# A change to a kernel

A Trainium2 kernel in raw Bass. Each change is traced through the code before it is run; then its result is given, and at the end why.

## The inputs

From the reference program:

~~~python
D_MODEL = 1024
BATCH = 1
SEQ = 512
DEPTH = 2
GRID_W = 64
CTX_LEN = 256
ROPE_THETA = 10000.0
EPS = 1e-6
NEG_INF = -1e30
Q_BLOCK = 128
D_FF = 4 * D_MODEL
MLA_HEADS = 8
MLA_NOPE = 64
MLA_ROPE = 32
MLA_V = 64
MLA_Q_RANK = 256
MLA_KV_RANK = 128
MLA_SCALE = (MLA_NOPE + MLA_ROPE) ** -0.5
DIFF_HEADS = 4
DIFF_HD = 64
DIFF_SCALE = DIFF_HD ** -0.5
GQA_HEADS = 8
GQA_KV_HEADS = 2
GQA_GROUP = GQA_HEADS // GQA_KV_HEADS
GQA_HD = 64
NA_HEADS = 8
NA_HD = 64
NA_WIN_ROWS = 8
NA_WIN_COLS = 16
NA_COL_CHUNK = 16
NA_COL_BAND = NA_COL_CHUNK + NA_WIN_COLS
HEAD_SCALE = GQA_HD ** -0.5
EVEN_SPLITS = (MLA_Q_RANK, MLA_KV_RANK, MLA_ROPE,
               DIFF_HEADS * 2 * DIFF_HD, DIFF_HEADS * 2 * DIFF_HD, DIFF_HEADS * 2 * DIFF_HD)
EVEN_IN = sum(EVEN_SPLITS)
EVEN_MIX = MLA_HEADS * MLA_V + DIFF_HEADS * 2 * DIFF_HD
ODD_IN = sum(ODD_SPLITS)
ODD_MIX = GQA_HEADS * GQA_HD + NA_HEADS * NA_HD
kernel_name = 'hybrid_flow_backbone'
_drawn_inputs = setup_inputs
def setup_inputs(seed: int = 0) -> dict:
    key = jax.random.key(seed)
    ks = jax.random.split(key, 22)
    n_even, n_odd = (DEPTH + 1) // 2, DEPTH // 2
    f32 = jnp.float32
    nrm = lambda k, shape: jax.random.normal(k, shape, f32)
    lin = lambda k, shape, fan_in: nrm(k, shape) * fan_in ** -0.5
    gain = lambda k, shape: 1.0 + 0.02 * nrm(k, shape)
    return {
        'x': nrm(ks[0], (BATCH, SEQ, D_MODEL)),
        'c': nrm(ks[1], (BATCH, D_MODEL)),
        'ctx': nrm(ks[2], (BATCH, CTX_LEN, D_MODEL)),
        'c_ctx': nrm(ks[3], (D_MODEL,)),
        'w_ada': lin(ks[4], (DEPTH, D_MODEL, 6 * D_MODEL), D_MODEL),
        'b_ada': 0.01 * nrm(ks[5], (DEPTH, 6 * D_MODEL)),
        'norm_g': gain(ks[6], (DEPTH, 4, D_MODEL)),
        'w_ff1': lin(ks[7], (DEPTH, D_MODEL, D_FF), D_MODEL),
        'w_ff2': lin(ks[8], (DEPTH, D_FF, D_MODEL), D_FF),
        'w_in_even': lin(ks[9], (n_even, D_MODEL, EVEN_IN), D_MODEL),
        'w_out_even': lin(ks[10], (n_even, EVEN_MIX, D_MODEL), EVEN_MIX),
        'mla_q_norm': gain(ks[11], (n_even, MLA_Q_RANK)),
        'mla_w_uq': lin(ks[12], (n_even, MLA_Q_RANK, MLA_HEADS * (MLA_NOPE + MLA_ROPE)), MLA_Q_RANK),
        'mla_kv_norm': gain(ks[13], (n_even, MLA_KV_RANK)),
        'mla_w_ukv': lin(ks[14], (n_even, MLA_KV_RANK, MLA_HEADS * (MLA_NOPE + MLA_V)), MLA_KV_RANK),
        'diff_lambda': 0.1 * nrm(ks[15], (n_even, 4, DIFF_HD)),
        'diff_subln': gain(ks[16], (n_even, 2 * DIFF_HD)),
        'w_in_odd': lin(ks[17], (n_odd, D_MODEL, ODD_IN), D_MODEL),
        'w_out_odd': lin(ks[18], (n_odd, ODD_MIX, D_MODEL), ODD_MIX),
        'gqa_qk_norm': gain(ks[19], (n_odd, 2, GQA_HD)),
        'na_rpb': 0.1 * nrm(ks[20], (n_odd, NA_HEADS, 2 * NA_WIN_ROWS - 1, 2 * NA_WIN_COLS - 1)),
    }
def setup_inputs(seed=0):
    import zlib
    import numpy as np
    out = dict(_drawn_inputs(seed))
    spreads = {}
    factors = {'b_ada': 2.724,
     'mla_q_norm': 8.0,
     'mla_kv_norm': 8.0,
     'diff_subln': 18.868,
     'gqa_qk_norm': 8.0,
     'na_rpb': 8.0}
    for name, (base, spread) in spreads.items():
        noise = np.random.default_rng([zlib.crc32(name.encode()), seed]).standard_normal(out[name].shape)
        drawn = base * np.exp(spread * noise) if base else spread * noise
        out[name] = __import__('jax').numpy.asarray(drawn.astype(out[name].dtype))
    for name, factor in factors.items():
        out[name] = (out[name] * factor).astype(out[name].dtype)
    return out
~~~

## The kernel

This version passes the check below. Parts that the changes do not touch are left out, as marked.

~~~python
from contextlib import ExitStack
import numpy as np
import concourse.bass as bass
from concourse import mybir
F32 = mybir.dt.float32
F32R = mybir.dt.float32r
BF16 = mybir.dt.bfloat16
I32 = mybir.dt.int32
ALU = mybir.AluOpType
ACT = mybir.ActivationFunctionType
AX = mybir.AxisListType
P = 128
D = 1024
KT = D // P
SEQ, CTX = 512, 256
TOK = SEQ + CTX
NT, NTL = TOK // P, SEQ // P
DFF = 4 * D
GRID_W, ROWS = 64, 8
EPS = 1e-6
UW = 256
UE = KT * UW
MLA_H, NOPE, ROPE, QH = 8, 64, 32, 96
MLA_SCALE = float(QH) ** -0.5
HEAD_SCALE = 0.125
LAM_INIT = 0.8 - 0.6
CHUNKS, CC, BAND = 4, 16, 32
# ... lines 28 to 30 left out
ODD_KINDS = ["gq", "gq", "gkv", "nq", "nq", "nk", "nk", "nv", "nv"]
FF_CHUNKS = DFF // (2 * UW)
C_G, C_B, C_C, C_QG, C_KG, C_SUB, C_END = 0, 64, 160, 176, 178, 179, 180
K_ID, K_ONE, K_END = 0, 128, 256
# ... lines 35 to 41 left out
def side_jobs():
    jobs, unit = [], 8
    for kind, h, t in attention_steps(0):
        here = []
        if kind == "mla" and h + 1 < MLA_H and t < 4:
            here.append(("head", h + 1, t))
        elif unit < 48:
# ... lines 49 to 57 stand in the diff
    steps = [attention_steps(0), attention_steps(1)]
# ... lines 59 to 70 stand in the diff
    loads += [("bias", na_bias[j].rearrange("p h k -> p (h k)")) for j in range(CHUNKS)]
# ... lines 72 to 74 left out
    with ExitStack() as stack:
        sem = lambda name: stack.enter_context(nc.semaphore(name))
        at = [1152]
        def place(name, shape, dt, offset=None):
            size = int(np.prod(shape[1:])) * (2 if dt == BF16 else 4)
            if offset is None:
                offset = at[0]
                at[0] += (size + 31) // 32 * 32
            return nc.alloc_sbuf_tensor_at(name, shape, dt, offset=offset)
        KB = 1024
# ... lines 85 to 91 stand in the diff
        B = at[0]
        xn = place("xn", [P, NT, D], F32)
# ... lines 94 to 99 stand in the diff
        cqT = place("cqT", [P, 2, TOK], F32, B)
        qrT = place("qrT", [P, 2, TOK], F32, B + 6 * KB)
        stage = place("stage", [P, 2, NT, UW], F32, B + 12 * KB)
        qslot = place("qslot", [P, 2, TOK], F32, B + 12 * KB)
# ... lines 104 to 119 stand in the diff
        tmp = place("tmp", [P, 4, 512], F32, S2)
# ... lines 121 to 123 left out
        nvc = place("nvc", [P, 2, 512], F32, S2 + 6 * KB)
        junk = place("junk", [P, D], BF16, S2 + 8 * KB)
# ... lines 126 to 131 stand in the diff
        tabs = place("tabs", [P, NTL, T_END], F32)
        colv = place("colv", [P, C_END], F32)
        rowv = place("rowv", [P, 384], F32)
        mods = place("mods", [P, 96, 2], F32)
# ... lines 136 to 141 stand in the diff
        neglam = place("neglam", [P, 1], F32)
# ... lines 143 to 151 left out
        rinv = place("rinv", [P, 4], F32)
        assert at[0] <= 229344, at[0]
        ident = kons[:, K_ID:K_ID + P]
        ones = kons[:, K_ONE:K_ONE + P]
# ... lines 156 to 161 stand in the diff
        s_band = sem("band_values_moved")
        s_out = sem("out_stored")
        s_job = sem("side_job_done")
# ... lines 165 to 167 left out
        s_f2 = sem("down_done")
        s_s = sem("scores_done")
        s_t = sem("probs_transposed")
        s_pv = sem("values_done")
        s_hi = sem("weights_hi_done")
        s_jobf = sem("side_job_copied")
        s_tga = sem("even_group_copied")
        s_gf = sem("product_copied")
# ... lines 176 to 182 left out
        s_lo = sem("weights_lo_done")
        s_tgd = sem("odd_group_copied")
        s_tlo = sem("activations_lo_done")
        s_xn = sem("normed")
# ... lines 187 to 190 left out
        s_mx = sem("max_done")
        s_pc = sem("diff_probs_combined")
# ... lines 193 to 199 left out
        s_silu = sem("silu_ready")
        s_zero = sem("accumulator_zeroed")
# ... lines 202 to 230 left out
        for u, kind in enumerate(ODD_KINDS):
# ... lines 232 to 245 left out
        def wait_groups_before(eng, n):
            wait_group_copied(eng, n - 1)
            wait_group_copied(eng, n - 2)
        def span(s):
# ... lines 250 to 256 stand in the diff
        G_IN0 = 0
# ... lines 258 to 260 left out
        G_IN1 = G_OUT0 + 4 * NT
        in1_tiles = [NTL if k in ("gq", "nq") else NT for k in ODD_KINDS]
# ... lines 263 to 281 stand in the diff
        for here in jobs:
# ... lines 283 to 288 left out
        RES = {"00": 0, "01": 6, "10": 12, "11": 16}
# ... lines 290 to 293 left out
        for tag, layer in (("gate00", 0), ("gate01", 0), ("gate10", 1), ("gate11", 1)):
# ... lines 295 to 299 left out
        def step_info(layer, i):
            kind, hd, t = steps[layer][i]
            tcol = slice(P * t, P * t + P)
            keys = [(0, SEQ), (SEQ, TOK)] if (layer == 1 or t < NTL) else [(SEQ, TOK)]
# ... lines 304 to 329 stand in the diff
            sp.dma_start(colv[:, :], cols).then_inc(s_small, 16)
# ... lines 331 to 348 stand in the diff
                if unit_before is not None:
                    sp.wait_ge(s_lo, unit_before + 1)
# ... lines 351 to 354 left out
                else:
                    src = w_ff2[layer].rearrange("(c k p) n -> c p k n", p=P, k=4)[
                        bass.ds(chunk, 1), :, :, 512 * half:512 * half + 512].rearrange("c p k n -> p (c k) n")
# ... lines 358 to 365 stand in the diff
                            src = stage[src_p:src_p + BAND, u % 2, i // 2:i // 2 + 3:2, :]
                            dst = nvb[BAND * i:BAND * i + BAND, j, :, UW * (u - 7):UW * (u - 7) + UW]
                            sp.dma_start(dst, src).then_inc(s_band, 16)
            def straight(r0, r1):
                for r in range(r0, r1):
# ... lines 371 to 378 stand in the diff
                    sp.dma_start(dst, src).then_inc(s_raw[r % 2], 16)
            def ff(layer, r0, w0):
# ... lines 381 to 388 left out
                with sp.Fori(0, 6) as i:
                    pair(i + 1, i * 4)
# ... lines 391 to 397 stand in the diff
            for t in range(NTL):
                sp.wait_ge(s_res, RES["11"] + t + 1)
# ... lines 400 to 406 stand in the diff
# ... lines 407 to 429 left out
            def side_job(job):
# ... lines 431 to 445 stand in the diff
                    if t < 2:
                        for k in range(2):
                            last = pe.matmul(bank(7, n, NOPE), wuq[:, k, QH * a:QH * a + NOPE], cqT[:, k, span(s)],
                                             start=(k == 0), stop=(k == 1))
                    else:
                        last = pe.matmul(bank(7, n, NOPE), wukv[:, P * a:P * a + NOPE], ckvT[:, span(s)],
                                         start=True, stop=True)
                last.then_inc(s_job, 1)
            def attention(layer):
                def scores(i):
                    sc, _, _ = step_info(layer, i)
                    kind, hd, t = steps[layer][i]
                    if kind == "mla" and t == 0:
# ... lines 459 to 465 stand in the diff
                        for kk in ks:
# ... lines 467 to 470 left out
                        last.then_inc(s_s, 1)
# ... lines 472 to 478 stand in the diff
# ... lines 479 to 483 left out
# ... lines 484 to 490 stand in the diff
                    _, vals, _ = step_info(layer, i)
# ... lines 492 to 531 left out
            def ff(layer, w0):
# ... lines 533 to 578 left out
                with pe.Fori(0, 3) as i:
                    for p in range(2):
                        hidden(p, w0 + 6 + 4 * p, i * 8, f1_base + 8 + 4 * p, i * 8)
                        down(1 - p, w0 + 8 + 4 * p, i * 8, f1_base + 8 + 4 * p, i * 8,
# ... lines 583 to 591 stand in the diff
# ... lines 592 to 668 left out
        def group_out(name):
# ... lines 670 to 689 left out
            if tag == "in0":
                if u == 0:
                    return cqT[:, f, cols_], colv[:, C_QG + f:C_QG + f + 1], None
                if u == 1:
# ... lines 694 to 710 stand in the diff
            src = bank(4 + n % 4, size, dst.shape[0])
            if len(dst.shape) > 2 and name[0] == "out1":
                src = src.rearrange("p (j r c) -> p j r c", j=CHUNKS, r=ROWS)
# ... lines 714 to 723 stand in the diff
# ... lines 724 to 742 left out
        def _(act):
# ... lines 744 to 754 stand in the diff
                        act.wait_ge(*before(i))
# ... lines 756 to 759 left out
            def copy_group(name):
# ... lines 761 to 763 left out
# ... lines 764 to 770 stand in the diff
                else:
                    ins = act.activation(dst, src, ACT.Copy)
                ins.then_inc(s_tga, 1)
            def split_groups(tag):
                lst = norm_list(tag)
                hi, _ = split_target(tag)
                for j in range(len(lst) + 1):
# ... lines 778 to 783 left out
                    if j >= 1:
# ... lines 785 to 788 left out
                        act.activation(hi[:, k, span(s)], tmp[:, n % 4, 0:width], ACT.Copy).then_inc(s_thi, 1)
            def side_copy(job):
# ... lines 791 to 799 stand in the diff
                    dst = (qslot if t < 2 else kslot)[0:NOPE, a % 2, span(s)]
                    act.activation(dst, bank(7, n, NOPE), ACT.Copy,
                                   scale=MLA_SCALE if t < 2 else 1.0).then_inc(s_jobf, 1)
            def input_projection(layer, w0, g):
# ... lines 804 to 810 stand in the diff
                    for t in range(NT if layer == 0 else in1_tiles[u]):
# ... lines 812 to 840 left out
            def attention(layer):
# ... lines 842 to 848 stand in the diff
# ... lines 849 to 853 left out
                    act.activation(pT[:, T % 2, half:len(vals), :].rearrange("p a b -> p (a b)"),
                                   bank(5, P * n), ACT.Copy).then_inc(s_ptb, 1)
                n = len(steps[layer])
                for i in range(n + 1):
# ... lines 858 to 864 stand in the diff
                                j = owner[s - 4]
# ... lines 866 to 878 stand in the diff
# ... lines 879 to 932 left out
# ... lines 933 to 942 stand in the diff
# ... lines 943 to 952 left out
# ... lines 953 to 959 stand in the diff
# ... lines 960 to 979 left out
# ... lines 980 to 985 stand in the diff
            posts = [0]
            def link(ins):
                vc[0] += 1
# ... lines 989 to 997 stand in the diff
# ... lines 998 to 1005 left out
            def copy_group(name):
# ... lines 1007 to 1009 left out
# ... lines 1010 to 1016 stand in the diff
# ... lines 1017 to 1034 left out
            def normalize(tag, layer_tiles):
                for b in range(layer_tiles // 2):
                    dve.wait_ge(s_sq, SQ[tag] + 2 * b + 2)
                    rsqrt_chain(8 + 2 * b, 2, D)
                    for t in (2 * b, 2 * b + 1):
# ... lines 1040 to 1046 stand in the diff
                for b in range(nt // 2):
# ... lines 1048 to 1054 left out
            def gate_diagonals(tag, layer, sub):
                for s in streams[layer]:
                    for half in range(2):
# ... lines 1058 to 1062 left out
                        dve.tensor_tensor(diag[:, :, :], ident.unsqueeze(1).broadcast_to([P, 4, P]),
# ... lines 1064 to 1069 stand in the diff
            def gain(layer, i):
# ... lines 1071 to 1142 left out
            def input_projection(layer, w0):
# ... lines 1144 to 1150 stand in the diff
                            copy_group((f"in{layer}", u - 1) + fs)
# ... lines 1152 to 1155 left out
            def attention(layer):
                def maxima(i):
# ... lines 1158 to 1164 stand in the diff
                        if kind == "na":
# ... lines 1166 to 1169 left out
                        dve.tensor_reduce(nmax[:, s % 4:s % 4 + 1], src, AX.X, ALU.max,
# ... lines 1171 to 1184 stand in the diff
                    dve.wait_ge(s_t, T + 1)
# ... lines 1186 to 1188 left out
                    dve.tensor_copy(pT[:, T % 2, 0:half, :].rearrange("p a b -> p (a b)"),
                                    bank(4, P * half)).then_inc(s_pta, 1)
                def output(i):
# ... lines 1192 to 1202 stand in the diff
                        dve.tensor_scalar(dst, src, rinv[:, s % 4:s % 4 + 1], None, ALU.mult).then_inc(s_oe, 1)
                n = len(steps[layer])
                for i in range(n + 2):
                    if i < n:
# ... lines 1207 to 1213 stand in the diff
                    if 1 <= i <= n:
# ... lines 1215 to 1220 stand in the diff
            def output_projection(layer, w0):
                for u in range(4):
                    split_lo(w0 + u + 1)
            def ff(layer):
# ... lines 1225 to 1269 left out
                    split_lo(W_IN1)
# ... lines 1271 to 1277 stand in the diff
            dve.wait_ge(s_ac, 1)
            link(dve.tensor_scalar(sexp[:, :], sexp[:, :], 1.0, None, ALU.add))
# ... lines 1280 to 1295 stand in the diff
# ... lines 1296 to 1316 left out
            for t in range(NT):
                o4 = otok[:, t, 512:1024].rearrange("p (b c) -> p b c", c=P)
# ... lines 1319 to 1325 stand in the diff
                link(scale_columns(layer, sub))
# ... lines 1327 to 1356 left out
    row, col = (t // GRID_W).astype(np.float32), (t % GRID_W).astype(np.float32)
# ... lines 1358 to 1375 left out
        cols_ = np.clip(kcol[None, :] - qcol[:, None] + 15, 0, 30)
        for hd in range(8):
            out[j, :, hd, :][seen] = rpb[hd][rows_, cols_][seen]
    return out
def kernel(**inputs):
# ... lines 1381 to 1398 left out
    for name, v in arrays.items():
        v = np.ascontiguousarray(v)
        feeds[f"in_{name}"] = v
        args.append(nc.dram_tensor(f"in_{name}", v.shape, mybir.dt.from_np(v.dtype), kind="ExternalInput").ap())
    args.append(nc.dram_tensor("out_h", (1, SEQ, D), F32, kind="ExternalOutput").ap())
    build(nc, *args)
    return run(nc, [feeds], core_ids=[0]).results[0]["out_h"]
~~~

## The check

Each version is built for the chip and then run in the instruction-level simulator with its race detector on. The run must end, and the outputs must be finite and agree with the reference within bounds. A version can fail by a data race, a semaphore race, a deadlock, NaN or inf, wrong values, a read of memory that it has not written, or a refusal by the build. The simulator fills memory that was never written with NaN and refuses most reads of bytes that still belong to an earlier tile. The race detector takes semaphore waits and drains, with what follows from them, as order. Queue order serves between TensorE's matmuls and transposes, except in the row-tile case below; on another engine it does not order a compute instruction's write after an earlier compute instruction's read, whatever the distance. It also counts as data races, when nothing orders them, two engines on one PSUM bank and 32-partition quadrant, reads included; two matmuls from different row tiles of one tiling mode into one bank and quadrant; and two Pool instructions in which different Q7 cores both read or both write the same 16 partitions, the cores being counted from each operand's start partition. A wait on an engine's compute instruction covers its earlier compute instructions. Most reads of SBUF or PSUM bytes last written under another tensor's name are refused, padding included.

## Change 1, to the kernel above

~~~diff
--- before.py
+++ after.py
@@ -49,9 +49,8 @@
             here.append(("ada", unit, 0))
             unit += 1
         jobs.append(here)
-    while unit < 48:
-        jobs[-1].append(("ada", unit, 0))
-        unit += 1
+    jobs[-1].append(("flush", 47, 0))
+    assert unit == 48
     return jobs
 def build(nc, x, ctx, cols, rows, consts, tables, na_bias, w_ada, w_ff1, w_ff2, w_in_even,
           w_out_even, w_uq, w_ukv, w_in_odd, w_out_odd, out):
@@ -59,12 +58,11 @@
     jobs = side_jobs()
     def win(w, c0):
         return w.rearrange("(k p) n -> p k n", p=P)[:, :, c0:c0 + UW]
-    loads = [("ada", win(w_ada[0], UW * a)) for a in range(8)]
+    loads = [("s", win(w_ada[0], UW * a)) for a in range(8)]
     loads += [("s", win(w_in_even[0], c0)) for c0 in EVEN_STARTS]
     for here in jobs:
-        loads += [("ada", win(w_ada[a // 24], UW * (a % 24))) for kind, a, _ in here if kind == "ada"]
-    after_attention0 = [("s", win(w_out_even[0], UW * u)) for u in range(4)]
-    loads += after_attention0
+        loads += [("s", win(w_ada[a // 24], UW * (a % 24))) for kind, a, _ in here if kind == "ada"]
+    loads += [("s", win(w_out_even[0], UW * u)) for u in range(4)]
     loads_ff0 = len(loads)
     loads += [("ff", None)] * 32
     loads += [("s", win(w_in_odd[0], c0)) for c0 in ODD_STARTS]
@@ -85,7 +83,9 @@
         raw = [place(f"raw{i}", [P, KT, UW], F32) for i in range(2)]
         whi = [place(f"whi{i}", [P, KT, UW], F32R) for i in range(2)]
         wlo = [place(f"wlo{i}", [P, KT, UW], F32R) for i in range(2)]
+        H = at[0]
         h = place("h", [P, NT, D], F32)
+        dqz = place("dqz", [P, 8, TOK], F32, H)
         A = at[0]
         ahi = place("ahi", [P, KT, TOK], F32R)
         alo = place("alo", [P, KT, TOK], F32R)
@@ -94,6 +94,7 @@
         C = at[0]
         uhi = place("uhi", [P, KT, TOK], F32R)
         ulo = place("ulo", [P, KT, TOK], F32R)
+        first_raw = [place(f"first_raw{i}", [P, KT, UW], F32, A + 8 * KB * i) for i in range(6)]
         otok = place("otok", [P, NT, D], F32, A)
         prob = place("prob", [P, 4, TOK], F32, A + 24 * KB)
         vmla = place("vmla", [P, NT, 512], F32, A + 36 * KB)
@@ -104,16 +105,18 @@
         kslot = place("kslot", [P, 2, TOK], F32, B + 18 * KB)
         wuq = place("wuq", [P, 2, MLA_H * QH], F32, C)
         wukv = place("wukv", [P, MLA_H * P], F32, C + 6 * KB)
-        dqT = place("dqT", [P, 4, TOK], F32, C + 10 * KB)
-        dkT = place("dkT", [P, 4, TOK], F32, C + 22 * KB)
-        dv = place("dv", [P, NT, 512], F32, C + 34 * KB)
+        dkT = place("dkT", [P, 4, TOK], F32, C + 10 * KB)
+        dv = place("dv", [P, NT, 512], F32, C + 22 * KB)
         gkT = place("gkT", [P, 2, TOK], F32, B)
         gv = place("gv", [P, NT, P], F32, B + 6 * KB)
-        gqT = place("gqT", [P, 4, SEQ], F32, C)
-        nqT = place("nqT", [P, 4, SEQ], F32, C + 8 * KB)
-        nkT = place("nkT", [P, 4, TOK], F32, C + 16 * KB)
-        nvb = place("nvb", [P, CHUNKS, 2, 512], F32, C + 28 * KB)
+        gqz = place("gqz", [P, 8, SEQ], F32, C)
+        nqz = place("nqz", [P, 8, SEQ], F32, C + 16 * KB)
+        nkT = place("nkT", [P, 4, TOK], F32, C + 32 * KB)
+        nvb = place("nvb", [P, CHUNKS, 2, 512], F32, A + 16 * KB)
+        prob1 = place("prob1", [P, 4, TOK], F32, A + 36 * KB)
+        G = at[0]
         gate = place("gate", [P, 2, D], F32)
+        mods4 = place("mods4", [P, 96, 4], F32, G)
         S2 = at[0]
         relu = place("relu", [P, 2, TOK], F32)
         rsq = place("rsq", [P, 2, TOK], F32)
@@ -126,6 +129,7 @@
         junk2 = place("junk2", [P, UW], BF16, S2 + 9 * KB)
         rt1 = place("rt1", [P, UW], F32, S2 + 10 * KB)
         rt2 = place("rt2", [P, UW], F32, S2 + 11 * KB)
+        modrow = [place("modrow0", [4, UW], F32, S2 + 10 * KB), place("modrow1", [4, UW], F32, S2 + 11 * KB)]
         krT = place("krT", [32, TOK], F32)
         diag = place("diag", [P, 4, P], F32, at[0] - 3 * KB)
         kons = place("kons", [P, K_END], F32)
@@ -136,6 +140,7 @@
         scl = place("scl", [P, 2, 2, KT, 2], F32)
         gcol = place("gcol", [P, 2, 2, KT, 2], F32)
         silu = place("silu", [P, KT, 2], F32)
+        silu4 = place("silu4", [P, KT, 4], F32R)
         sexp = place("sexp", [P, 2 * KT], F32)
         subc = place("subc", [P, 1], F32)
         lamt = place("lamt", [P, 2], F32)
@@ -156,6 +161,7 @@
         ps = stack.enter_context(nc.psum_tensor("ps", [P, 8 * 512], F32))
         bank = lambda b, n=512, rows=P: ps[0:rows, 512 * b:512 * b + n]
         s_raw = [sem("raw_loaded0"), sem("raw_loaded1")]
+        s_first = [sem(f"first_raw_loaded{i}") for i in range(6)]
         s_small = sem("small_loaded")
         s_x = sem("x_loaded")
         s_mlaw = sem("mla_weights_loaded")
@@ -250,7 +256,7 @@
             return slice(0, SEQ) if s == 0 else slice(SEQ, TOK)
         def tiles(s):
             return range(0, NTL) if s == 0 else range(NTL, NT)
-        W_IN0, W_OUT0, W_FF0 = 0, 8, 12
+        W_IN0, W_ADA, W_OUT0, W_FF0 = 8, 16, 56, 60
         W_IN1 = W_FF0 + 32
         W_OUT1 = W_IN1 + 9
         W_FF1 = W_OUT1 + 4
@@ -263,19 +269,21 @@
         G_OUT1 = G_IN1 + sum(in1_tiles)
         G_END = G_OUT1 + 4 * NTL
         n_steps0 = len(steps[0])
-        s_first, count = {}, 0
+        s_first_, count = {}, 0
         for layer in range(2):
             for i, st in enumerate(steps[layer]):
-                s_first[layer, i] = count
+                s_first_[layer, i] = count
                 count += 2 if st[0] == "diff" else 1
         S_TOTAL = count
         T0 = {0: 0, 1: n_steps0}
         raw_index = {"ff0": loads_ff0, "ff1": loads_ff1}
         raw_of_unit = [r for r, l in enumerate(loads) if l[0] in ("s", "ff")]
-        ada_raw = [r for r, l in enumerate(loads) if l[0] == "ada"]
+        ada_unit = lambda a: a if a < 8 else W_ADA + a - 8
         bias_raw = [r for r, l in enumerate(loads) if l[0] == "bias"]
         job_count = 8
         job_index = {("ada", a, 0): a for a in range(8)}
+        job_index["flush", 7, 0] = job_count
+        job_count += 1
         for t in range(4):
             job_index["head", 0, t] = job_count
             job_count += 1
@@ -304,26 +312,26 @@
             ktiles = list(range(NT)) if (layer == 1 or t < NTL) else list(range(NTL, NT))
             if kind == "mla":
                 sc = [(qslot[0:QH, hd % 2, tcol], [kslot[0:QH, hd % 2, a:b] for a, b in keys])]
-                vals = [vmla[:, k, 64 * hd:64 * hd + 64] for k in ktiles]
+                vals = [vmla[:, k, P * (hd // 2):P * (hd // 2) + P] for k in ktiles]
                 return sc, vals, otok[:, t, 64 * hd:64 * hd + 64]
             if kind == "diff":
-                sc = [(dqT[64 * m:64 * m + 64, hd, tcol],
-                       [dkT[64 * m:64 * m + 64, hd, a:b] for a, b in keys]) for m in range(2)]
+                sc = [(dqz[:, 2 * hd + m, tcol], [dkT[:, hd, a:b] for a, b in keys]) for m in range(2)]
                 vals = [dv[:, k, P * hd:P * hd + P] for k in ktiles]
                 return sc, vals, otok[:, t, 512 + P * hd:512 + P * hd + P]
-            r0 = 64 * (hd % 2)
             if kind == "gqa":
-                g = hd // 4
-                sc = [(gqT[r0:r0 + 64, hd // 2, tcol], [gkT[r0:r0 + 64, g, a:b] for a, b in keys])]
-                vals = [gv[:, k, 64 * g:64 * g + 64] for k in ktiles]
+                sc = [(gqz[:, hd, tcol], [gkT[:, hd // 4, a:b] for a, b in keys])]
+                vals = [gv[:, k, :] for k in ktiles]
                 return sc, vals, otok[:, t, 64 * hd:64 * hd + 64]
-            kk = nkT[r0:r0 + 64, hd // 2, 0:SEQ].rearrange("p (r c) -> p r c", c=GRID_W)
+            kk = nkT[:, hd // 2, 0:SEQ].rearrange("p (r c) -> p r c", c=GRID_W)
             b0 = BAND_START[t]
-            sc = [(nqT[r0:r0 + 64, hd // 2, tcol],
-                   [kk[:, :, b0:b0 + BAND], nkT[r0:r0 + 64, hd // 2, SEQ:TOK]])]
-            vals = [nvb[:, t, k, 64 * hd:64 * hd + 64] for k in range(2)]
-            vals += [nvc[:, k, 64 * hd:64 * hd + 64] for k in range(2)]
+            sc = [(nqz[:, hd, tcol], [kk[:, :, b0:b0 + BAND], nkT[:, hd // 2, SEQ:TOK]])]
+            pair = slice(P * (hd // 2), P * (hd // 2) + P)
+            vals = [nvb[:, t, k, pair] for k in range(2)] + [nvc[:, k, pair] for k in range(2)]
             return sc, vals, otok[:, t, 512 + 64 * hd:512 + 64 * hd + 64]
+        def value_half(layer, i):
+            kind, hd, _ = steps[layer][i]
+            return 64 * (hd // 4 if kind == "gqa" else hd % 2)
+        probs = [prob, prob1]
         block = stack.enter_context(nc.Block())
         @block.sync
         def _(sp):
@@ -331,18 +339,18 @@
             sp.dma_start(rowv[:, :], rows.partition_broadcast(P)).then_inc(s_small, 16)
             sp.dma_start(kons[:, :], consts).then_inc(s_small, 16)
             sp.dma_start(tabs[:, :, :], tables.rearrange("(t p) n -> p t n", p=P)).then_inc(s_small, 16)
-            sp.dma_start(h[:, 0:NTL, :], x[0].rearrange("(t p) d -> p t d", p=P)).then_inc(s_x, 16)
-            sp.dma_start(h[:, NTL:NT, :], ctx[0].rearrange("(t p) d -> p t d", p=P)).then_inc(s_x, 16)
+            def load_h():
+                sp.dma_start(h[:, 0:NTL, :], x[0].rearrange("(t p) d -> p t d", p=P)).then_inc(s_x, 16)
+                sp.dma_start(h[:, NTL:NT, :], ctx[0].rearrange("(t p) d -> p t d", p=P)).then_inc(s_x, 16)
+            for r in range(6):
+                if r == 3:
+                    load_h()
+                sp.dma_start(first_raw[r][:, :, :], loads[r][1]).then_inc(s_first[r], 16)
             sp.dma_start(wuq[:, :, :], w_uq[0].rearrange("(k p) n -> p k n", p=P)).then_inc(s_mlaw, 16)
             sp.dma_start(wukv[:, :], w_ukv[0]).then_inc(s_mlaw, 16)
             def slot_free(r):
-                kind = loads[r][0]
-                if kind == "ada":
-                    a = ada_raw.index(r)
-                    job = [("ada", u, 0) for u in range(8)] + [j for here in jobs for j in here if j[0] == "ada"]
-                    sp.wait_ge(s_job, job_index[job[a]] + 1)
-                elif kind == "bias":
-                    sp.wait_ge(s_mx, s_first[1, 32 + 8 * bias_raw.index(r) + 7] + 1)
+                if loads[r][0] == "bias":
+                    sp.wait_ge(s_mx, s_first_[1, 32 + 8 * bias_raw.index(r) + 7] + 1)
                 else:
                     sp.wait_ge(s_lo, raw_of_unit.index(r) + 1)
             def ff_load(layer, kind, chunk, half, r, unit_before):
@@ -358,8 +366,8 @@
                     dst = raw[r % 2][:, :, :].rearrange("p k n -> p (k n)").rearrange("p (k n) -> p k n", n=512)
                 sp.dma_start(dst, src).then_inc(s_raw[r % 2], 16)
             def band_moves():
+                sp.wait_ge(s_gf, G_OUT1)
                 for u in (7, 8):
-                    sp.wait_ge(s_gf, G_IN1 + sum(in1_tiles[:u + 1]))
                     for j in range(CHUNKS):
                         for i in range(4):
                             src_p = GRID_W * (i % 2) + BAND_START[j]
@@ -371,8 +379,11 @@
                     kind, src = loads[r]
                     if kind == "bias" and r == bias_raw[0]:
                         band_moves()
-                    if r >= 2:
+                    if r >= 8:
                         slot_free(r - 2)
+                    if r == W_OUT0 + 2:
+                        sp.wait_ge(s_s, s_first_[1, 0])
+                        load_h()
                     dst = raw[r % 2][:, :, :]
                     if kind == "bias":
                         dst = dst.rearrange("p k n -> p (k n)")
@@ -391,7 +402,7 @@
                 pair(7, 24)
                 ff_load(layer, 2, 7, 0, r0, w0 + 28)
                 ff_load(layer, 2, 7, 1, r0 + 1, w0 + 29)
-            straight(0, loads_ff0)
+            straight(6, loads_ff0)
             ff(0, loads_ff0, W_FF0)
             straight(loads_ff0 + 32, loads_ff1)
             ff(1, loads_ff1, W_FF1)
@@ -400,7 +411,13 @@
                 sp.dma_start(out[0, P * t:P * t + P, :], h[:, t, :]).then_inc(s_out, 16)
             sp.wait_ge(s_out, 16 * NTL)
         def wait_raw(eng, r):
-            eng.wait_ge(s_raw[r % 2], 16 * (r // 2 + 1))
+            if r < 6:
+                eng.wait_ge(s_first[r], 16)
+            else:
+                eng.wait_ge(s_raw[r % 2], 16 * (r // 2 - 2))
+        def raw_slot(w):
+            r = raw_of_unit[w]
+            return first_raw[r] if r < 6 else raw[r % 2]
         @block.tensor
         def _(pe):
             def transposes(name, parts):
@@ -431,15 +448,19 @@
                 kind, a, t = job
                 m = job_index[job]
                 pe.wait_ge(s_jobf, m) if m else None
-                if kind == "ada":
-                    r = ada_raw[a]
-                    wait_raw(pe, r)
-                    if a == 0:
-                        pe.wait_ge(s_silu, 2)
-                    for mt in range(2):
+                if kind in ("ada", "flush"):
+                    before = a if kind == "flush" else a - 1 if a not in (0, 8) else None
+                    if before is not None:
+                        for mt in range(2):
+                            last = pe.transpose(bank(7)[:, UW + 4 * mt:UW + 4 * mt + 4],
+                                                modrow[before % 2][0:4, P * mt:P * mt + P], ident[0:4, 0:4])
+                    if kind == "ada":
+                        w = ada_unit(a)
+                        pe.wait_ge(s_lo, w + 1)
                         for k in range(KT):
-                            last = pe.matmul(bank(7)[:, 2 * mt:2 * mt + 2], raw[r % 2][:, k, P * mt:P * mt + P],
-                                             silu[:, k, :], start=(k == 0), stop=(k == KT - 1))
+                            for part in (whi, wlo):
+                                last = pe.matmul(bank(7, UW, 4), silu4[:, k, :], part[w % 2][:, k, :],
+                                                 start=(k == 0 and part is whi), stop=(k == KT - 1 and part is wlo))
                 else:
                     s = t % 2
                     n = SEQ if s == 0 else CTX
@@ -459,7 +480,7 @@
                         pe.wait_ge(s_jobf, job_index["head", hd, 3] + 1)
                         pe.wait_ge(s_qr, hd + 1)
                     for m, (q, ks) in enumerate(sc):
-                        s = s_first[layer, i] + m
+                        s = s_first_[layer, i] + m
                         if s >= 2:
                             pe.wait_ge(s_ex, s - 1)
                         col = 0
@@ -472,7 +493,7 @@
                 def probs_t(i):
                     T = T0[layer] + i
                     kind = steps[layer][i][0]
-                    s = s_first[layer, i]
+                    s = s_first_[layer, i]
                     _, vals, _ = step_info(layer, i)
                     if kind == "diff":
                         pe.wait_ge(s_pc, i - 48 + 1)
@@ -484,7 +505,7 @@
                     half = len(vals) // 2
                     for k in range(len(vals)):
                         b, col = (4, P * k) if k < half else (5, P * (k - half))
-                        last = pe.transpose(bank(b)[:, col:col + P], prob[:, s % 4, P * k:P * k + P], ident)
+                        last = pe.transpose(bank(b)[:, col:col + P], probs[layer][:, s % 4, P * k:P * k + P], ident)
                     last.then_inc(s_t, 1)
                 def values(i):
                     T = T0[layer] + i
@@ -583,9 +604,11 @@
                              f2_base + per * (p + 1), i * (2 * per))
                 down(1, w0 + 30, 0, f1_base + 32, 0, f2_base + 7 * per, 0)
             pe.wait_ge(s_small, 64)
+            pe.wait_ge(s_silu, 3)
             for a in range(8):
                 side_job(("ada", a, 0))
-            pe.wait_ge(s_jobf, 8)
+            side_job(("flush", 7, 0))
+            pe.wait_ge(s_jobf, 9)
             norm_transposes("pre00", xn)
             def in_groups(layer, u):
                 for f, s in (inproj0 if layer == 0 else inproj1)[u]:
@@ -694,17 +717,26 @@
                     return ((ckvT[:, cols_], colv[:, C_KG:C_KG + 1], None) if f == 0 else
                             (krT[0:32, cols_], None, None))
                 if u < 4:
-                    return dqT[:, 2 * (u - 2) + f, cols_], HEAD_SCALE, None
+                    return dqz[:, 2 * (2 * (u - 2) + f), cols_], HEAD_SCALE, None
                 return dkT[:, 2 * (u - 4) + f, cols_], None, None
             kind = ODD_KINDS[u]
             if kind == "gq":
-                return gqT[:, 2 * u + f, cols_], HEAD_SCALE, None
+                return gqz[:, 2 * (2 * u + f), cols_], HEAD_SCALE, None
             if kind == "gkv":
                 return gkT[:, f, cols_], None, None
             if kind == "nq":
-                return (nqT[:, 2 * (u - 3) + f, :].rearrange("p (j r c) -> p r j c", j=CHUNKS, r=ROWS),
+                return (nqz[:, 2 * (2 * (u - 3) + f), :].rearrange("p (j r c) -> p r j c", j=CHUNKS, r=ROWS),
                         HEAD_SCALE, None)
             return nkT[:, 2 * (u - 5) + f, cols_], None, None
+        def is_query_pair(name):
+            return (name[0] == "in0" and name[1] in (2, 3)) or (name[0] == "in1" and ODD_KINDS[name[1]] in ("gq", "nq"))
+        def second_tile(name):
+            u, f, s = name[1:]
+            if name[0] == "in0":
+                return dqz[:, 2 * (2 * (u - 2) + f) + 1, span(s)]
+            if ODD_KINDS[u] == "gq":
+                return gqz[:, 2 * (2 * u + f) + 1, :]
+            return nqz[:, 2 * (2 * (u - 3) + f) + 1, :].rearrange("p (j r c) -> p r j c", j=CHUNKS, r=ROWS)
         def group_in(name, dst):
             n = tg_index[name]
             size = int(np.prod(dst.shape[1:]))
@@ -714,10 +746,16 @@
             elif len(dst.shape) > 2:
                 src = src.rearrange("p (r j c) -> p r j c", j=CHUNKS, r=ROWS)
             return src
+        def zeroed(eng, name):
+            eng.wait_ge(s_zero, 2 if name[0] == "in0" else 6)
         def split_target(tag):
             return (ahi, alo) if tag.startswith("pre") else (uhi, ulo)
         def unit_end(w):
-            if W_IN0 <= w < W_OUT0:
+            if w < W_IN0:
+                return s_job, w + 1
+            if W_ADA <= w < W_OUT0:
+                return s_job, job_index["ada", w - W_ADA + 8, 0] + 1
+            if W_IN0 <= w < W_ADA:
                 return s_g, G_IN0 + NT * (w - W_IN0 + 1)
             if W_OUT0 <= w < W_FF0:
                 return s_g, G_OUT0 + NT * (w - W_OUT0 + 1)
@@ -744,11 +782,14 @@
             ac = [0]
             def split_hi(w, dyn=0, dyn_end=0, dyn_raw=0):
                 r = raw_of_unit[w]
-                act.wait_ge(s_raw[r % 2], 16 * (r // 2 + 1) + dyn_raw)
+                if r < 6:
+                    act.wait_ge(s_first[r], 16)
+                else:
+                    act.wait_ge(s_raw[r % 2], 16 * (r // 2 - 2) + dyn_raw)
                 if w >= 2:
                     end, value = unit_end(w - 2)
                     act.wait_ge(end, value + dyn_end)
-                act.activation(whi[w % 2][:, :, :], raw[r % 2][:, :, :], ACT.Copy).then_inc(s_hi, 1)
+                act.activation(whi[w % 2][:, :, :], raw_slot(w)[:, :, :], ACT.Copy).then_inc(s_hi, 1)
             def square_sums(count_, srcs, dst, before=None):
                 for i, src in enumerate(srcs):
                     if before:
@@ -764,7 +805,11 @@
                 act.wait_ge(s_tg, n + 1)
                 dst, scale, bias = group_out(name)
                 src = group_in(name, dst)
-                if bias is not None:
+                if is_query_pair(name):
+                    zeroed(act, name)
+                    act.activation(dst[0:64], src[0:64], ACT.Copy, scale=scale)
+                    ins = act.activation(second_tile(name)[64:P], src[64:P], ACT.Copy, scale=scale)
+                elif bias is not None:
                     ins = act.activation(dst, src, ACT.Identity, bias=bias, scale=scale)
                 elif scale is not None:
                     ins = act.activation(dst, src, ACT.Copy, scale=scale)
@@ -791,9 +836,14 @@
                 kind, a, t = job
                 m = job_index[job]
                 act.wait_ge(s_job, m + 1)
-                if kind == "ada":
-                    act.activation(mods[:, 2 * a:2 * a + 2, :].rearrange("p a b -> p (a b)"), bank(7, 4),
-                                   ACT.Copy).then_inc(s_jobf, 1)
+                if kind in ("ada", "flush"):
+                    before = a if kind == "flush" else a - 1 if a not in (0, 8) else None
+                    if before is not None:
+                        ins = act.activation(mods4[:, 2 * before:2 * before + 2, :].rearrange("p a b -> p (a b)"),
+                                             bank(7)[:, UW:UW + 8], ACT.Copy)
+                    if kind == "ada":
+                        ins = act.activation(modrow[a % 2][:, :], bank(7, UW, 4), ACT.Copy)
+                    ins.then_inc(s_jobf, 1)
                 else:
                     s = t % 2
                     n = SEQ if s == 0 else CTX
@@ -804,7 +854,7 @@
                 n_units = 8 if layer == 0 else 9
                 groups_of = inproj0 if layer == 0 else inproj1
                 for u in range(n_units):
-                    if u + 1 < n_units:
+                    if u + 1 < n_units or layer == 0:
                         split_hi(w0 + u + 1)
                     if u >= 2 and groups_of[u - 2]:
                         act.wait_ge(s_tg, tg_index[(f"in{layer}", u - 2) + groups_of[u - 2][-1]] + 1)
@@ -842,7 +892,7 @@
                 owner = {}
                 for i in range(len(steps[layer])):
                     for m in range(2 if steps[layer][i][0] == "diff" else 1):
-                        owner[s_first[layer, i] + m] = i
+                        owner[s_first_[layer, i] + m] = i
                 def probs_b(i):
                     T = T0[layer] + i
                     _, vals, _ = step_info(layer, i)
@@ -858,7 +908,7 @@
                     if i < n:
                         sc, _, _ = step_info(layer, i)
                         for m, (q, ks) in enumerate(sc):
-                            s = s_first[layer, i] + m
+                            s = s_first_[layer, i] + m
                             width = sum(int(np.prod(k.shape[1:])) for k in ks)
                             act.wait_ge(s_mx, s + 1)
                             if s - 4 in owner:
@@ -866,13 +916,15 @@
                                 act.wait_ge(s_t, T0[layer] + j + 1)
                                 if steps[layer][j][0] != "diff":
                                     act.wait_ge(s_oe, T0[layer] + j + 1)
-                            act.activation(prob[:, s % 4, 0:width], ps[:, 1024 * (s % 2):1024 * (s % 2) + width],
+                            act.activation(probs[layer][:, s % 4, 0:width], ps[:, 1024 * (s % 2):1024 * (s % 2) + width],
                                            ACT.Exp, bias=nmax[:, s % 4:s % 4 + 1], scale=1.0,
                                            accum_out=rsum[:, s % 4:s % 4 + 1]).then_inc(s_ex, 1)
                     if i >= 1:
                         probs_b(i - 1)
                     if layer == 0 and i < n:
                         for job in jobs[i]:
+                            if job[0] == "ada":
+                                split_hi(ada_unit(job[1]) + 1)
                             side_copy(job)
             def output_projection(layer, w0, g):
                 nt = NT if layer == 0 else NTL
@@ -933,10 +985,15 @@
             act.activation(sexp[:, :], colv[:, C_C:C_C + 2 * KT], ACT.Exp, scale=-1.0).then_inc(s_ac, 1)
             act.wait_ge(s_vc, 1)
             act.activation(lamt[:, :], lamt[:, :], ACT.Exp).then_inc(s_ac, 1)
+            split_hi(0)
+            for a in range(2):
+                split_hi(a + 1)
+                side_copy(("ada", a, 0))
             pre_squares("pre00", NT, None)
-            for a in range(8):
+            for a in range(2, 8):
+                split_hi(a + 1)
                 side_copy(("ada", a, 0))
-            split_hi(0)
+            side_copy(("flush", 7, 0))
             act.wait_ge(s_mod, 1)
             split_groups("pre00")
             input_projection(0, W_IN0, G_IN0)
@@ -953,7 +1010,6 @@
             for t in range(4):
                 side_copy(("head", 0, t))
             attention(0)
-            split_hi(W_OUT0)
             act.wait_ge(s_mod, 2)
             split_groups("out0")
             for s in streams[0]:
@@ -980,6 +1036,17 @@
             for half in range(2):
                 copy_group(("gate11", 0, half))
             ff(1)
+        @block.gpsimd
+        def _(pool):
+            def zero_halves(tiles_):
+                pairs = tiles_[:, :, :].rearrange("p (f two) n -> p f two n", two=2)
+                pool.memset(pairs[64:P, :, 0, :], 0.0).then_inc(s_zero, 1)
+                pool.memset(pairs[0:64, :, 1, :], 0.0).then_inc(s_zero, 1)
+            pool.wait_ge(s_xn, NT)
+            zero_halves(dqz)
+            pool.wait_ge(s_f2, 16 * NT)
+            zero_halves(gqz)
+            zero_halves(nqz)
         @block.vector
         def _(dve):
             vc = [0]
@@ -989,9 +1056,8 @@
                 ins.then_inc(s_vc, 1)
                 dve.wait_ge(s_vc, vc[0])
             def split_lo(w, dyn=0):
-                r = raw_of_unit[w]
                 dve.wait_ge(s_hi, w + 1 + dyn)
-                dve.tensor_tensor(wlo[w % 2][:, :, :], raw[r % 2][:, :, :], whi[w % 2][:, :, :].bitcast(F32),
+                dve.tensor_tensor(wlo[w % 2][:, :, :], raw_slot(w)[:, :, :], whi[w % 2][:, :, :].bitcast(F32),
                                   ALU.subtract).then_inc(s_lo, 1)
             def rsqrt_chain(c0, n, width):
                 v, a, y, c = chv[:, c0:c0 + n], cha[:, c0:c0 + n], chy[:, c0:c0 + n], chi[:, c0:c0 + n]
@@ -1010,7 +1076,11 @@
                 dve.wait_ge(s_tg, n + 1)
                 dst, scale, bias = group_out(name)
                 src = group_in(name, dst)
-                if bias is not None:
+                if is_query_pair(name):
+                    zeroed(dve, name)
+                    dve.tensor_scalar(dst[0:64], src[0:64], scale, None, ALU.mult)
+                    ins = dve.tensor_scalar(second_tile(name)[64:P], src[64:P], scale, None, ALU.mult)
+                elif bias is not None:
                     ins = dve.tensor_scalar(dst, src, scale, bias, ALU.mult, ALU.add)
                 elif scale is not None:
                     ins = dve.tensor_scalar(dst, src, scale, None, ALU.mult)
@@ -1040,7 +1110,8 @@
                         dve.tensor_scalar(xn[:, t, :], h[:, t, :], rstd[:, 8 + t:9 + t], None,
                                           ALU.mult).then_inc(s_xn, 1)
             def residual(tag, nt, gtag):
-                n_res = RES[tag]
+                if tag == "00":
+                    dve.wait_ge(s_x, 64)
                 for s in streams[int(tag[0])]:
                     for half in range(2):
                         wait_group_copied(dve, tg_index[gtag, s, half])
@@ -1064,6 +1135,7 @@
                                           col.unsqueeze(2).broadcast_to([P, 4, P]), ALU.mult).then_inc(s_dg, 1)
                         copy_group((tag, s, half))
             def modulation(lo_, hi_):
+                link(dve.tensor_tensor(mods[:, lo_:hi_, :], mods4[:, lo_:hi_, 0:2], mods4[:, lo_:hi_, 2:4], ALU.add))
                 link(dve.tensor_tensor(mods[:, lo_:hi_, :], mods[:, lo_:hi_, :],
                                        colv[:, C_B + lo_:C_B + hi_].unsqueeze(2).broadcast_to([P, hi_ - lo_, 2]),
                                        ALU.add))
@@ -1144,7 +1216,7 @@
                 n_units = 8 if layer == 0 else 9
                 groups_of = inproj0 if layer == 0 else inproj1
                 for u in range(n_units):
-                    if u + 1 < n_units:
+                    if u + 1 < n_units or layer == 0:
                         split_lo(w0 + u + 1)
                     if u >= 1:
                         for fs in groups_of[u - 1]:
@@ -1158,7 +1230,7 @@
                     kind, hd, t = steps[layer][i]
                     sc, _, _ = step_info(layer, i)
                     for m, (q, ks) in enumerate(sc):
-                        s = s_first[layer, i] + m
+                        s = s_first_[layer, i] + m
                         width = sum(int(np.prod(k.shape[1:])) for k in ks)
                         src = ps[:, 1024 * (s % 2):1024 * (s % 2) + width]
                         dve.wait_ge(s_s, s + 1)
@@ -1171,14 +1243,14 @@
                                           negate=True).then_inc(s_mx, 1)
                 def combine(i):
                     _, vals, _ = step_info(layer, i)
-                    s, w = s_first[layer, i], P * len(vals)
+                    s, w = s_first_[layer, i], P * len(vals)
                     a, b = s % 4, (s + 1) % 4
                     dve.wait_ge(s_ex, s + 2)
                     link(dve.reciprocal(rinv[:, a:b + 1], rsum[:, a:b + 1]))
                     link(dve.tensor_tensor(rinv[:, b:b + 1], rinv[:, b:b + 1], neglam[:, :], ALU.mult))
-                    link(dve.tensor_scalar(prob[:, a, 0:w], prob[:, a, 0:w], rinv[:, a:a + 1], None, ALU.mult))
-                    dve.scalar_tensor_tensor(out=prob[:, a, 0:w], in0=prob[:, b, 0:w], scalar=rinv[:, b:b + 1],
-                                             in1=prob[:, a, 0:w], op0=ALU.mult, op1=ALU.add).then_inc(s_pc, 1)
+                    link(dve.tensor_scalar(probs[layer][:, a, 0:w], probs[layer][:, a, 0:w], rinv[:, a:a + 1], None, ALU.mult))
+                    dve.scalar_tensor_tensor(out=probs[layer][:, a, 0:w], in0=probs[layer][:, b, 0:w], scalar=rinv[:, b:b + 1],
+                                             in1=probs[layer][:, a, 0:w], op0=ALU.mult, op1=ALU.add).then_inc(s_pc, 1)
                 def probs_a(i):
                     T = T0[layer] + i
                     _, vals, _ = step_info(layer, i)
@@ -1192,11 +1264,12 @@
                     T = T0[layer] + i
                     kind = steps[layer][i][0]
                     _, vals, dst = step_info(layer, i)
-                    s = s_first[layer, i]
+                    s = s_first_[layer, i]
                     if kind != "diff":
                         link(dve.reciprocal(rinv[:, s % 4:s % 4 + 1], rsum[:, s % 4:s % 4 + 1]))
                     dve.wait_ge(s_pv, T + 1)
-                    src = bank(6, dst.shape[1])
+                    c0 = 0 if kind == "diff" else value_half(layer, i)
+                    src = bank(6)[:, c0:c0 + dst.shape[1]]
                     if kind == "diff":
                         dve.tensor_copy(dst, src).then_inc(s_oe, 1)
                     else:
@@ -1207,7 +1280,7 @@
                         maxima(i)
                         kind, hd, t = steps[layer][i]
                         if kind == "mla" and t == 1 and hd + 1 < MLA_H:
-                            dve.wait_ge(s_s, s_first[0, NT * hd])
+                            dve.wait_ge(s_s, s_first_[0, NT * hd])
                             rope_rows(hd + 1)
                     if i >= 2:
                         output(i - 2)
@@ -1215,6 +1288,10 @@
                         probs_a(i - 1)
                     if i < n and steps[layer][i][0] == "diff":
                         combine(i)
+                    if layer == 0 and i < n:
+                        for job in jobs[i]:
+                            if job[0] == "ada":
+                                split_lo(ada_unit(job[1]) + 1)
             def rope_rows(hd):
                 r0 = ROPE * (hd % 4)
                 dve.tensor_copy(qslot[NOPE:QH, hd % 2, :], qrT[r0:r0 + ROPE, hd // 4, :]).then_inc(s_qr, 1)
@@ -1271,7 +1348,7 @@
                 down(f2b + 7 * per + nt, 1, 0)
             dve.wait_ge(s_small, 64)
             lam4 = rowv[:, 0:256].rearrange("p (a b c) -> p a b c", a=2, b=2)
-            prod = rt1[:, 0:128].rearrange("p (a c) -> p a c", a=2)
+            prod = diag[:, 0, :].rearrange("p (a c) -> p a c", a=2)
             dve.tensor_tensor(prod, lam4[:, :, 0, :], lam4[:, :, 1, :], ALU.mult).then_inc(s_silu, 1)
             dve.wait_ge(s_silu, 1)
             link(dve.tensor_reduce(lamt[:, :], prod, AX.X, ALU.add))
@@ -1280,16 +1357,23 @@
             link(dve.reciprocal(sexp[:, :], sexp[:, :]))
             dve.tensor_tensor(silu[:, :, :].rearrange("p a b -> p (a b)"), colv[:, C_C:C_C + 2 * KT], sexp[:, :],
                               ALU.mult).then_inc(s_silu, 1)
+            dve.wait_ge(s_silu, 2)
+            link(dve.tensor_copy(silu4[:, :, 0:2], silu[:, :, :]))
+            dve.tensor_tensor(silu4[:, :, 2:4], silu[:, :, :], silu4[:, :, 0:2].bitcast(F32),
+                              ALU.subtract).then_inc(s_silu, 1)
             dve.wait_ge(s_ac, 2)
             link(dve.tensor_tensor(neglam[:, :], lamt[:, 1:2], lamt[:, 0:1], ALU.subtract))
             link(dve.tensor_scalar(neglam[:, :], neglam[:, :], -LAM_INIT, None, ALU.add))
             link(dve.tensor_scalar(subc[:, :], colv[:, C_SUB:C_SUB + 1], 1.0 - LAM_INIT, None, ALU.mult))
+            for w in range(3):
+                split_lo(w)
             normalize("pre00", NT)
-            dve.wait_ge(s_jobf, 8)
+            for w in range(3, 9):
+                split_lo(w)
+            dve.wait_ge(s_jobf, 9)
             modulation(0, 16)
             scale_columns(0, 0).then_inc(s_mod, 1)
             dve.wait_ge(s_mod, 1)
-            split_lo(0)
             split_groups("pre00")
             input_projection(0, W_IN0)
             dve.wait_ge(s_gf, G_QR + NT)
@@ -1319,7 +1403,6 @@
                 dve.tensor_tensor(o4, o4, rstd[:, 4 * t:4 * t + 4].unsqueeze(2).broadcast_to([P, 4, P]),
                                   ALU.mult)
             stage_ready()
-            split_lo(W_OUT0)
             dve.wait_ge(s_jobf, job_count)
             modulation(16, 96)
             for layer, sub in ((0, 1), (1, 0), (1, 1)):
~~~

### Trace

1. Hunks in order.
- `side_jobs`: one `("flush", 47, 0)` replaces the tail loop. `loads`: ada loads become kind "s".
- `dqz` on h's bytes; `first_raw` 0..5 on A; `dkT`, `dv`, `gqz`, `nqz`, `nkT` on C; `nvb`, `prob1` on A; `mods4` on gate; `modrow` on rt1/rt2; new `silu4`.
- Six `s_first` semaphores; unit bases 8, 16, 56, 60; the step dict becomes `s_first_`; a flush job index.
- `step_info`: 128-partition operands, paired value columns.
- SP: h loaded twice, first six loads apart, `band_moves` waits once.
- PE ada job: transposes of the previous row, then silu4 stationary, weights moving, bank 7.
- Query pairs copied as two halves; Pool zeroes the rest on `s_zero`.
- ACT/DVE: split_hi/split_lo also for ada units; residual "00" waits `s_x` 64; `modulation` adds hi and lo parts.

2. Jobs. Layer 0 has 8·6 + 4·6 = 72 steps. Heads take 7·4 = 28, leaving 44 for 40 ada jobs, so `assert unit == 48` holds. `modrow[47 % 2]` is read by the final flush.

3. Units. There are 8 + 8 + 40 + 4 = 60 loads before ff0, matching `W_FF0 = 60`. Load 6 is the first on `s_raw[0]`: `16 * (6 // 2 - 2)` = 16. Load 7 gives 16 on `s_raw[1]`, and load 56 gives 16·26: loads 6, 8, ..., 56 are 26. Load 8 needs slot 0 back, and `slot_free(6)` waits `s_lo` 7, after both readers of raw 6.

4. Split order. ACT runs split_hi 0,1; copy 0; split 2; copy 1; squares; then splits 3..8. DVE runs split_lo 0..2, normalize, 3..8. Can the two lock? PE job 0 needs `s_lo` 1, job 1 needs 2. ACT's split 2 waits `unit_end(0)` = `s_job` 1. Normalize waits for squares, which need copy 1 and the loads of h. At a=2, split_hi(3) waits `s_job` 2. At a=7, split_hi(8) is W_IN0's first unit, so removing the old `split_hi(0)`/`split_lo(0)` is matched. In0's u=7 splits unit 16; job 8 splits 17 after `unit_end(15)`; job 47 splits 56, which replaces the removed `split_hi(W_OUT0)`. DVE mirrors it. In attention, from job 9 on, ACT's split for job a waits on its load and on job a-1, and PE's job a needs a split made one job earlier. No cycle in the printed lines; PE's job placement is left out.

5. `wlo` reuse: DVE's split_lo(2) rewrites `wlo[0]` read by PE job 0. It waits `s_hi` 3, and ACT had waited `s_job` 1 before that. Closed through ACT.

6. `first_raw` against `ahi`/`alo`: six blocks of 8 KiB fill exactly 48 KiB from A, and xn starts after. ACT writes ahi only after `act.wait_ge(s_mod, 1)`; DVE increments s_mod after all nine split_lo. DVE's alo writes follow its own reads, and its `dve.wait_ge(s_mod, 1)` covers them.

7. The ada job. `silu4[:, k, :]` is [128,4], `part[w % 2][:, k, :]` is [128,256], so the output is [4,256]: `bank(7, UW, 4)`. Both operands are F32R, written by DVE as F32R, and `pe.wait_ge(s_silu, 3)` covers both halves. All sixteen matmuls form one group. Does its start disturb the transposes in columns 256..263 of the same bank? The Trainium skill's PSUM page says the first matmul clears bits, not data, over the bank, and nothing accumulates onto those columns. The transposes are [4,128] fp32 with `ident[0:4, 0:4]`, giving [128,4] each; ACT reads 8 columns into `mods4[:, 2*before:2*before+2, :]`. The layout agrees, and columns 0,1 plus 2,3 sum silu's high and low parts.

8. modrow and bank 7 across jobs. ACT writes `modrow[a % 2]` after `s_job` m+1; PE reads it in the next ada job after `s_jobf` m; it is rewritten at a+2, after PE's a+1. Job 8 skips the previous row because flush 7 took it. Head jobs share bank 7 but every job waits for the previous copy. Nine early jobs match both waits on 9.

9. modrow over rt1/rt2. The lambda product moves to `diag`, finished before krT on those bytes. DVE's use of rt1 for rotation precedes `rope_rows`, which increments `s_qr`; PE's first scores wait for that, and job 8 comes at step 4. junk ends at S2+10 KiB where modrow0 starts. Closed as far as printed.

10. dqz on h. Both are 24 KiB. Pool waits `s_xn` NT, and each normalize waited `s_sq`, so squares and normalization have read h. Query copies wait `s_zero` 2. The second load waits `s_s >= s_first_[1, 0]` = 48 + 48 = 96, all layer-0 scores. It sits before load 58, while job 47 needs only load 56, so attention cannot wait on it. Residual "00" waits `s_x` 64, four DMAs. No printed reader comes between.

11. Pool. The two memsets take partitions 64..127 and 0..63, hence disjoint 16-partition groups; likewise the next four. gqz/nqz cover C..C+32 KiB, over uhi/ulo. `pool.wait_ge(s_f2, 16 * NT)` is 96; with eight chunks of 2·NT this is the end of ff0's downs, though per's line is left out. In1 waits 6 = 2 + 2 + 2. Other uses of `s_zero` and `n_res` would lie in left-out lines; the printed ones show only the declaration of s_zero and the removed assignment.

12. Query halves. For in0, u=2, f=1: tiles 2 and 3, head 1's maps, as `dqz[:, 2 * hd + m]` reads. For gq, u=1, f=1: tiles 6,7. For nq the second tile uses the same "p r j c" view as `dst`, so slices 0:64 and 64:P of src match. Each half starts at a matching partition. Zeros cancel the other half of a shared key tile, so scores are unchanged. Only the second copy increments, which covers the first.

13. Values. For mla, `P * (hd // 2)` holds heads 2j and 2j+1, and output takes column `64 * (hd % 2)`. For gqa it takes `64 * (hd // 4)` of both KV heads. For na the pair rule is the same. Bank 6 needs 128 columns; PE's value matmul is left out, yet it takes `vals` and discards dst.

14. Layer-1 memory. nvb is A+16..32 KiB, prob1 A+36..48, and otok uses four tiles, A..A+16. nkT ends at C+44. Do band DMAs overwrite ahi/alo under a running matmul? `sp.wait_ge(s_gf, G_OUT1)` means every in1 product is copied, hence computed. Its target equals the old wait for u=8, so no new block on SP. prob1 is written after scores, later on PE than in1.

15. mods4 over gate. `modulation(16, 96)` reads it with links before the gate diagonals, and gate is written only after those go through PE. Space grows by 128 bytes for silu4; the total cannot be formed, since several sizes are left out.

16. Weighing: no fault found. The riskiest new access is dqz on h, closed by `pool.wait_ge(s_xn, NT)`, the `s_s` wait and `dve.wait_ge(s_x, 64)`. Remaining doubt is in left-out lines: other s_zero uses, the SBUF total, PE's job placement. The forecast is a pass.

Verdict before the run: it passes the check (chance of passing: 75 in 100).

### Result

The version passed the check.

## Why change 1 passed

A near version failed with a data race:

~~~text
PsumBankConflict: PSUM bank conflict (core 0): Activation READ(ps) and the earlier PE WRITE(ps) both use PSUM bank 7, partitions 0-31, and nothing orders them: the earlier instruction is PE instruction #156 and engine Activation is only synchronized with PE instructions through #144.
Prior Instruction I-630 :  PE Matmult out=[dt.float32@ps_set+3712:[[4096, 128], [1, 128]]] in=[dt.float32@kons_104_set:[[256, 128], [1, 128]], dt.float32@xn_59_set+5248:[[6144, 128], [1, 128]]] start_tensor_calc=True stop_tensor_calc=True is_transpose=True tile_size=(128, 128) tile_position=(0, 0)  update:S[transposes_done]++1
[cut]
~~~

From that version to this one:

~~~diff
--- before.py
+++ after.py
@@ -382,5 +382,5 @@
                     if r >= 8:
                         slot_free(r - 2)
-                    if r == W_OUT0:
+                    if r == W_OUT0 + 2:
                         sp.wait_ge(s_s, s_first_[1, 0])
                         load_h()
@@ -609,4 +609,5 @@
                 side_job(("ada", a, 0))
             side_job(("flush", 7, 0))
+            pe.wait_ge(s_jobf, 9)
             norm_transposes("pre00", xn)
             def in_groups(layer, u):
~~~

The easiest break is PSUM bank 7 at the handover from modulation to the first normalized transposes. The last early job, `side_job(("flush", 7, 0))`, leaves 8 columns that ACT reads by `bank(7)[:, UW:UW + 8]`. `norm_transposes("pre00", xn)` follows on PE, and by the `bank(4 + n % 4, ...)` of `group_in` group n = 3 falls in bank 7 too. The lines of `norm_transposes` are left out, but the near version's message shows its write there.

The passing version prints `pe.wait_ge(s_jobf, 9)` between them: eight ada copies plus one flush copy, so ACT has finished reading.

The near version lacks that line, and its message fits. The PE write at ps+3712 is 7·512 + 128, bank 7, columns 128 to 255, a transpose of `xn`. ACT is ordered only through PE #144, while the write is #156. The message does not name the ACT instruction, but the count does: eight ada jobs of 16 matmuls, a pair of transposes in each of jobs 1 to 7 and the flush's pair make 128 + 14 + 2 = 144. ACT's last wait on PE was thus for the flush job, and its read of bank 7 is the flush copy. The columns differ (256 to 263), but the check's rule, and the Trainium skill's PSUM page for the chip, go by bank and quadrant, not address.

The other differing line moves the reload of h from load 56 to load 58. Job 47's `split_hi` needs load 56, which would wait for all 96 layer-0 scores; a deadlock there is likely, not run.

The trace in hindsight. The forecast was right. One statement is false: step 7 says that both F32R operands are written by DVE, but `whi` is written by ACT (`act.activation(whi[w % 2][:, :, :], ...)`). The order still holds, because PE waits for `s_lo` and `split_lo` waits for `s_hi` first. Step 11's "likewise the next four" holds only within each pair: the `gqz` and `nqz` memsets of one half touch the same partitions, which is safe because they start at the same partition and so use the same cores. The deciding place was only half covered: step 8 counts "Nine early jobs match both waits on 9", and 8 + 1 = 9 holds, but it never sets the flush copy's read of bank 7 against the `pre00` transposes that reach bank 7 at group 3. Step 16 names dqz on h as riskiest, while the near run failed at bank 7. Step 10 does close the other differing line: load 58 against job 47's load 56. The pass settles the doubts of steps 4, 9, 11 and 13, which rested on left-out lines (PE's job placement, rt1 use, `per`, the value matmul), for the simulator only; that of step 15 (the space total) is settled by the build, through the printed `assert at[0] <= 229344, at[0]`.

To carry over. When a change adds a last job that another engine copies out of a PSUM bank, check that the next PE writer of that bank, whatever columns it uses, waits for the new copy count.
